# A change to a kernel

A Trainium2 kernel in raw Bass. Each change is traced through the code before it is run; then its result is given, and at the end why.

## The inputs

From the reference program:

~~~python
D_MODEL = 1024
BATCH = 1
SEQ = 512
DEPTH = 1
CHUNK = 64
N_META = 16
EPS = 1e-6
POOL_GROUPS = 4
POOL_WINDOWS = (2, 4, 8, 16)
POOL_WIDTH = D_MODEL // 4
POOL_GDIM = POOL_WIDTH // POOL_GROUPS
CONV_WIDTH = D_MODEL // 4
CONV_KSIZE = 31
FOX_HEADS = 8
FOX_HEAD_DIM = 64
FOX_WIDTH = FOX_HEADS * FOX_HEAD_DIM
Q_BLOCK = 128
N_BRANCH = 3
IN_SPLITS = (POOL_WIDTH, CONV_WIDTH, CONV_WIDTH, FOX_WIDTH, FOX_WIDTH, FOX_WIDTH, FOX_HEADS, N_BRANCH * D_MODEL)
N_IN = sum(IN_SPLITS)
N_GROUPS = 4
EXPERTS_PER_GROUP = 4
N_EXPERTS = N_GROUPS * EXPERTS_PER_GROUP
TOP_K = 2
EXPERT_HIDDEN = D_MODEL // 4
DEPTH_2 = 2
HEAD_DIM = 64
N_HEADS = D_MODEL // HEAD_DIM
A_KV_HEADS = 4
CMP_BLOCK = 32
CMP_STRIDE = 16
CMP_HIDDEN = 256
SEL_BLOCK = 64
N_SELECT = 16
WINDOW_A = 512
QUERY_BLOCK = 128
B_KV_HEADS = 2
WINDOW_B = 128
N_A_LAYERS = max(1, DEPTH_2 // 2)
D_FF = 2816
CONV_WIDTH_2 = 3
ROPE_THETA = 10000.0
NEG = -1e30
FORCE = 1e6
A_IN_COLS = sum(A_SPLIT)
def setup_inputs(seed=0):
    out = dict(first_inputs(seed))
    for name, value in second_inputs(seed + 1).items():
        if name != "x":
            out[name + "_2"] = value
    return out
def setup_inputs(seed=0):
    import zlib
    import numpy as np
    out = dict(_drawn_inputs(seed))
    spreads = {}
    factors = {'pool_b': 4.098,
     'conv_b': 4.715,
     'conv_ln_g': 3.561,
     'conv_ln_b': 4.772,
     'router_g_b': 3.297,
     'router_e_b': 8.0,
     'norm_attn_2': 7.506,
     'norm_ffn_2': 2.764,
     'kv_norm_2': 8.0,
     'b_sinks_2': 20.997,
     'ffn_conv_b_2': 2.81,
     'final_norm_2': 8.075}
    for name, (base, spread) in spreads.items():
        noise = np.random.default_rng([zlib.crc32(name.encode()), seed]).standard_normal(out[name].shape)
        drawn = base * np.exp(spread * noise) if base else spread * noise
        out[name] = jnp.asarray(drawn.astype(out[name].dtype))
    for name, factor in factors.items():
        out[name] = (out[name] * factor).astype(out[name].dtype)
    return out
~~~

## The kernel

This version passes the check below. Parts that the changes do not touch are left out, as marked.

~~~python
from contextlib import ExitStack
import numpy as np
import concourse.bass as bass
from concourse import mybir
F32 = mybir.dt.float32
F32R = mybir.dt.float32r
ALU = mybir.AluOpType
ACT = mybir.ActivationFunctionType
AX = mybir.AxisListType.X
P = 128
D = 1024
C = D // P
SEQ, META = 512, 16
# ... lines 14 to 18 left out
NEG = -1e30
# ... lines 20 to 24 left out
N_EXP, EXP_HID = 16, 256
NH, A_G, B_G = 16, 4, 2
# ... lines 27 to 47 left out
PAIRED = PICKS * SEQ
TILES = PAIRED // P
CELLS = TILES + N_EXP - 1
M_HID, M_OUT = 4, 2
M_UNITS = CELLS * (M_HID + M_OUT)
# ... lines 53 to 55 left out
VECS = [("norm1", 8), ("norm2", 8), ("final1", 8), ("attn0", 8), ("ffn0", 8), ("kv", 8), ("attn1", 8), ("ffn1", 8),
        ("final2", 8), ("pool_b", 2), ("pool_s", 2), ("conv_b", 2), ("ln_g", 2), ("ln_b", 2), ("conv_w", 2 * KS),
        ("bforget", 1), ("fw0", 2 * FC * 4), ("fw1", 2 * FC * 4), ("sink", NH), ("rbias", N_GRP + N_EXP),
        ("prio", 4), ("eps", 1), ("one", 1), ("slot", TILES), ("bound", TILES - 1), ("expert", N_EXP - 1), ("cell", CELLS),
# ... lines 60 to 65 left out
CONSTS = [("ident", P), ("ones", P), ("rot", P), ("causal", P), ("band", 2 * P), ("poolw", 2 * P),
# ... lines 67 to 73 left out
STAGES = [("n1", 1), ("in1", 11), ("pool", 2), ("v1", 8), ("ln", 1), ("k1a", 1), ("lnv", 1), ("k1b", 3), ("ot1", 4), ("merge", 48), ("wo1", 8),
          ("n2", 1), ("router", 1), ("routerT", 1), ("xt", 2 * QT), ("rank", 1), ("gath", C), ("slots", 1), ("cells", 2 * CELLS), ("scat", C),
# ... lines 76 to 109 left out
PAIRS2 = NH // 2
BRANCHES = 3
NCP = NC + 1
BLOCKS = [(0, 0), (1, 0), (0, 1), (1, 1), (2, 0), (2, 1)]
STEPS = [(_x, _kt) for _x, (_b, _half) in enumerate(BLOCKS) for _kt in range(QT if _b else 1)]
LAST = [max(_i for _i, (_y, _kt) in enumerate(STEPS) if _y == _x) for _x in range(len(BLOCKS))]
MAXES = [(_t, _half, _b) for _t in reversed(range(QT)) for _half in range(2) for _b in (1, 2)]
N_STEPS, N_BLOCKS, N_MAXES = len(STEPS), len(BLOCKS), len(MAXES)
def sum_row(pair, half, b):
    return 32 * (pair % 4) + 8 * (pair // 4) + BRANCHES * half + b
def max_column(half, b):
    return (HD if half == 0 else 0) + (2 if b == 0 else b - 1)
def mask_column(half):
    return (HD if half == 0 else 0) + 32
def at(i, stride, base=0):
    return i * stride + base
# ... lines 126 to 136 left out
S0 = {_name: sum(list(SUMS.values())[:_i]) for _i, _name in enumerate(SUMS)}
ADD0 = {_name: _i * (C - 2) for _i, _name in enumerate(("n1", "n2", "nf0", "na1", "nf_1", "nfin"))}
def split_before(m):
# ... lines 140 to 142 left out
    return M_SPLIT * step - 1 + u - (u > M_HID) if m < M_UNITS - M_OUT else M_SPLIT * CELLS - 1 + (m == M_UNITS - 1) * 0
# ... lines 144 to 151 left out
def output_done(c):
    return M_UNITS if c == CELLS - 1 else 6 * c + 10
def hidden_result(c):
    return R["cells"] + (2 * c - 1 if c else 0)
def output_result(c):
    return R["cells"] + (2 * c + 2 if c < CELLS - 1 else 2 * CELLS - 1)
ROPE0 = {"rope2": 1, "q3": 13, "k3": 21}
DONE0 = {"fg": 0, "ln": 1, "router": 3, "nf1": 4, "ffn0": 6, "ffn1": 6 + FC}
def build(nc, stream, experts, x_in, vecs_in, consts_in, invcnt_in, iota_in, out):
    with ExitStack() as ctx:
        def sb(name, shape, dt=F32):
            return ctx.enter_context(nc.sbuf_tensor(name, shape, dt))
        def sem(name):
            return ctx.enter_context(nc.semaphore(name))
# ... lines 166 to 192 left out
        WSLOT = sb("slot_weight", [P, TILES, N_EXP])
        RSLOT = sb("slot_root", [P, TILES])
        TOKEN = sb("slot_token", [P, TILES])
        WALK = sb("cell_walk", [P, 2, CELLS + 1], mybir.dt.int32)
# ... lines 197 to 199 left out
        def over(name, shape, dt=F32, at=None):
            size = 4
            for s in shape[1:]:
                size *= s
            start = cursor[0] if at is None else at
            if at is None:
                cursor[0] += -(-size // 32) * 32
            assert start + size <= end_bytes, (name, start + size, end_bytes)
            return nc.alloc_sbuf_tensor_at(name, shape, dt, offset=arena_at + start)
        Q1 = over("q1", [P, 4, T1])
        K1 = over("k1", [P, 4, T1])
        V1 = over("v1", [P, QT + 1, FOX_W])
        nf_at = cursor[0]
        NF = over("neg_cum_logf", [P, FOX_H, T1], F32R)
        OT1 = over("o_tok1", [P, QT + 1, FOX_W])
        cursor[0] = nf_at
        apad = over("a_pad", [P, 2, 16 + T1])
        sum2 = over("sum2", [P, 2, 16 + T1])
        sum4 = over("sum4", [P, 2, 16 + T1])
        sum8 = over("sum8", [P, 16 + T1])
        glu = over("glu", [P, 2, KS - 1 + T1])
        sig = over("sig", [P, 2, T1])
        inv = over("inv_count", [P, 2, T1])
        def placed(name, offset, shape, dt=F32):
            return nc.alloc_sbuf_tensor_at(name, shape, dt, offset=offset)
        KB = 1024
        XG = placed("x_slots", arena_at, [P, TILES, D])
        XTH = placed("x_token_hi", arena_at + 32 * KB, [P, QT, D], F32R)
        XTL = placed("x_token_lo", arena_at + 48 * KB, [P, QT, D], F32R)
        GAT = placed("slot_of_token", arena_at + 64 * KB, [P, QT, PAIRED], F32R)
        YH = placed("y_slots_hi", arena_at, [P, TILES, D], F32R)
        Y = placed("y_slots", arena_at + 32 * KB, [P, TILES, D])
        YL = placed("y_slots_lo", arena_at + 32 * KB, [P, TILES, D], F32R)
# ... lines 233 to 235 left out
        XC = [placed("x_cell_even", ev_at, [P, 2, D], F32R), placed("x_cell_odd", arena_at + 80 * KB, [P, 2, D], F32R)]
# ... lines 237 to 258 left out
        CROSS = brief("crossings", [P, N_EXP - 1, TILES - 1])
        ORDER = brief("crossing_order", [P, N_EXP - 1])
        PAST = brief("experts_past", [P, CELLS, N_EXP - 1])
        CELL = brief("cell_of", [P, 2, CELLS])
        COMB = brief("comb_parts", [P, QT, FOUND], F32R)
        OWN = brief("slot_expert", [P, 2, TILES, N_EXP])
# ... lines 265 to 269 left out
        KS1 = over("keys_hi_twice", [P, 2, A_G, SEQ], F32R)
        KS2 = over("keys_lo_and_max", [P, 2, A_G, SEQ], F32R)
        BLK = [over("cmp_blocks_k", [P, CMP_B // 2, CMP_ROWS], at=ks1_at), over("cmp_blocks_v", [P, CMP_B // 2, CMP_ROWS], at=ks1_at + blk_bytes)]
        VV = over("values_and_ones", [P, 2, 2, QT, 3 * HD])
        KC1 = over("cmp_keys_hi_twice", [P, 2, 2, 32], F32R)
        KC2 = over("cmp_keys_lo_and_max", [P, 2, 2, 32], F32R)
        VC = over("cmp_values_and_ones", [P, 2, 3 * HD])
        roots_at = arena_at + cursor[0]
        COSR2 = over("cos_over_roots", [P, SEQ])
        SINR2 = over("sin_over_roots", [P, SEQ])
        GATES = over("gates", [P, SEQ])
        CHOOSE = over("choose_shares", [P, BRANCHES, P], F32R)
        IDA = over("ident_nsa", [P, P], F32R)
        CAUR = over("causal_nsa", [P, P], F32R)
        def in_lo(name, c, shape, dt=F32):
            return placed(name, lo_at + c * T1 * 4, shape, dt)
        EO = placed("kv_even_odd", lo_at, [P, 4, 2, SEQ // 2])
        PAIR = placed("kv_pairs", lo_at + 8 * KB, [P, 4, 2, SEQ // 2])
        HIDT = placed("cmp_hidden_rows", lo_at, [P, 2, CMP_HID])
        HIDC = placed("cmp_hidden", lo_at + 2 * KB, [P, 2, CMP_ROWS])
        KCMP = placed("k_cmp", lo_at + 3 * KB, [P, 2, 32])
        KF = in_lo("keys", 4, [P, 4, T1])
        Q2 = placed("queries", arena_at, [P, PAIRS2, T1])
# ... lines 293 to 298 left out
        QS = [lo_pair("q_parts_first", 0), lo_pair("q_parts_second", 4)] + [qs_ring[n % 3] for n in range(PAIRS2 - 2)]
        qm_ring = [two_of("q_and_max_a", x_at + 8 * KB, x_at + 10 * KB), two_of("q_and_max_b", x_at + 12 * KB, x_at + 14 * KB)]
        QM = [lo_pair("q_and_max_first", 2)] + [qm_ring[n % 2] for n in range(PAIRS2 - 1)]
        PT = placed("probs_turned", x_at + 16 * KB, [P, 4, SEQ])
# ... lines 303 to 311 left out
        Q3 = over("q3", [P, 8, SEQ])
        K3 = over("k3", [P, SEQ])
        V3 = over("v3", [P, QT, P])
        IDR = over("ident_r", [P, P], F32R)
        BANDR = over("band_r", [P, 2 * P], F32R)
        COSR = over("cos_over_root", [P, SEQ])
        SINR = over("sin_over_root", [P, SEQ])
        VFM = over("v_feature_major", [P, SEQ])
# ... lines 320 to 380 left out
        cmax_masked = sem("cmax_masked")
        cmax_read = sem("cmax_read")
        max_turned = sem("max_turned")
        max_rows = sem("max_rows")
        st_done = sem("st_done")
        exp_done = sem("exp_done")
        pv_done = sem("pv_done")
        o_kept = sem("o_kept")
        sum_moved = sem("sum_moved")
        inverted = sem("inverted")
        share_ready = sem("share_ready")
        share_hi = sem("share_hi")
        share_lo = sem("share_lo")
        spread_done = sem("spread_done")
# ... lines 395 to 419 left out
        def const(name, width=None, rows=P, start=0):
            a = C0[name] + start
            return consts[0:rows, a:a + (width if width else dict(CONSTS)[name])]
        def vec(name, i=0):
            return vecs[:, V0[name] + i:V0[name] + i + 1]
        ident = const("ident")
        def moe_slot(kind, s):
            base, more = {"raw": (raw, raw_more), "hi": (w_hi, w_hi_more), "lo": (w_lo, w_lo_more)}[kind]
            return base[:, s, :] if s < SLOTS else more[:, s - SLOTS, :]
# ... lines 429 to 471 left out
        def values(kind, i, n, width, j):
            half = ITEMS[kind][n][0]
            if kind == "fox":
                return V1[0:width, j, bass.ds(at(i, P, half * HD), HD)]
# ... lines 476 to 530 left out
        def _(sp):
# ... lines 532 to 549 left out
            for c in range(1, CELLS):
                before = sp.value_load(WALK[0:1, 1, c - 1:c], min_val=0, max_val=6 * (N_EXP - 1))
                now = sp.value_load(WALK[0:1, 1, c:c + 1], min_val=0, max_val=6 * (N_EXP - 1))
                for u in range(6):
# ... lines 554 to 556 left out
                    sp.dma_start(moe_slot("raw", m % M_SLOTS), experts[bass.ds((now if u < M_HID else before) + u, 1), :, :].rearrange("o p n -> p (o n)"))\
# ... lines 558 to 575 left out
            for p in range(PAIRS2):
                for x, (b, half) in enumerate(BLOCKS):
# ... lines 578 to 595 left out
        def _(pool):
# ... lines 597 to 604 left out
            for k in range(TILES):
                pool.memset(Y[:, k, :], 0.0).then_inc(y_zeroed, 1)
            pool.wait_ge(lin_done, L0["scat"] + C)
            pool.memset(VV[:, :, :, :, HD:2 * HD].rearrange("p b g t n -> p (b g t) n"), 1.0).then_inc(ones_set, 1)
            pool.memset(VC[:, :, HD:2 * HD], 1.0).then_inc(ones_set, 1)
            pool.wait_ge(unit_used, U["wo2"])
            pool.memset(SUMROWS[:, :], 1.0).then_inc(rows_set, 1)
            pool.memset(SHAREH[:, :].bitcast(F32), 0.0).then_inc(rows_set, 1)
            pool.memset(SHAREL[:, :].bitcast(F32), 0.0).then_inc(rows_set, 1)
            pool.wait_ge(oa_ready, PAIRS2)
            pool.memset(EV[:, :, 0:2], 0.0).then_inc(pads_zeroed, 1)
        @block.tensor
        def _(pe):
            def take_pair(r):
                if not isinstance(r, int) or r >= PAIRS:
                    pe.wait_ge(lin_free, r - (PAIRS - 1))
            def three(outs_, slot, k, moving, start, stop):
                for p, (wt, part) in enumerate(((w_hi, 0), (w_hi, 1), (w_lo, 0))):
                    for o, m in zip(outs_, moving):
                        last = pe.matmul(o, wt[:, slot, k * P:(k + 1) * P], m[part], start=start and p == 0, stop=stop and p == 2,
                                         skip_group_check=True)
# ... lines 626 to 632 left out
            def unit(n, slot, r, rslot, t, src, ready=None, chunks=range(KC), first=True, last=True, ends=True, late=False, marks=True):
# ... lines 634 to 637 left out
                for j, k in enumerate(chunks):
# ... lines 639 to 657 left out
            def turn(r, source, t):
                take_pair(r)
                tiles = token_tiles1() if t == T1 else [(P * i, 0, P * i, P) for i in range(QT)]
                for first, bank, col, rows in tiles:
                    mm = pe.transpose(pair(r)[0:rows, bank, col:col + P], source[:, first:first + rows], ident)
                mm.then_inc(lin_done, 1)
            def token_units(n0, r0, count, t, src, spare0, scaled0=None):
                for x, (c, turned_) in enumerate(turning_order(count)):
# ... lines 666 to 674 left out
            def norm_sum(stage, r, t, chunks=C):
                take_pair(r)
                for c in range(chunks):
                    s = SQ0[stage] + c
                    pe.wait_ge(sq_ready, s + 1)
                    for o, a in ((0, 0), (1, HALF)) if t == T1 else ((0, 0),):
                        w = HALF if t == T1 else T2
                        mm = pe.matmul(pair(r)[:, o, 0:w], const("ones"), SQ[:, s % 2, a:a + w],
                                       start=c == 0, stop=c == chunks - 1, skip_group_check=True)
                    mm.then_inc(sq_used, 1)
            def rotate(e, r, width=T2):
                take_pair(r)
                pe.matmul(pair(r)[:, 0, 0:width], const("rot"), staged(e, width), start=True, stop=True).then_inc(lin_done, 1)
# ... lines 688 to 703 left out
            def attention(kind, results):
                body, depth, lag = len(ITEMS[kind]), DEPTH[kind], LAG[kind]
                fox = kind == "fox"
                def step(i, n):
                    if exists(kind, i, n):
# ... lines 709 to 717 left out
                        if kind == "swa":
                            pe.matmul(scores(kind, n)[:, 0:keys], IDR[:, :], BANDR[:, 2 * P - keys:], start=True, stop=False,
                                      skip_group_check=True)
                        for c in range(0, keys, 512):
                            w = min(512, keys - c)
                            mm = pe.matmul(scores(kind, n)[:, c:c + w], q, k[:, c:c + w], start=kind != "swa", stop=kind != "fox",
                                           skip_group_check=kind in ("fox", "swa"))
                            if kind == "fox":
                                mm = pe.matmul(scores(kind, n)[:, c:c + w], ones2[:, :], NF[:, at(i, 2, ITEMS[kind][n][0]), c:c + w],
                                               start=False, stop=True, skip_group_check=True)
                        mm.then_inc(s_done, 1)
                    if exists(kind, i, n - lag):
                        a = number(kind, i, n - lag)
                        _, m = home(kind, i, n - lag)
# ... lines 732 to 734 left out
                        by = ident
# ... lines 736 to 738 left out
                        for col, width, dst, _ in key_tiles(kind, m):
# ... lines 740 to 744 left out
                    if exists(kind, i, n - lag - 1) and not (meta and exists(kind, i, n - lag)):
# ... lines 746 to 750 left out
                        def output(c, m, j, first, last):
                            _, width, src, tile = key_tiles(kind, m)[j]
# ... lines 753 to 771 left out
            def turn_outputs(r0, count, ot, t):
                for c in range(count):
                    take_pair(r0 + c)
                    if t == T1:
                        pe.transpose(pair(r0 + c)[:, 1, 0:META], ot[0:META, 0, c * P:(c + 1) * P], ident[0:META, 0:META])
                    for i in range(QT):
                        mm = pe.transpose(pair(r0 + c)[:, 0, i * P:(i + 1) * P], ot[:, i + (t == T1), c * P:(c + 1) * P], ident)
# ... lines 779 to 783 left out
            def gathered_sum(stage, t):
                take_pair(R[stage])
                for x in range(2):
# ... lines 787 to 790 left out
                    for o, a in ((0, 0), (1, HALF)) if t == T1 else ((0, 0),):
                        w = HALF if t == T1 else T2
                        mm = pe.matmul(pair(R[stage])[:, o, 0:w], const("ones"), SQ[:, x, a:a + w],
                                       start=x == 0, stop=x == 1, skip_group_check=True)
# ... lines 795 to 864 left out
            for i in range(QT):
                for part, x in enumerate((XH, XL)):
# ... lines 867 to 875 left out
            pe.matmul(pair(r)[:, 0, 0:QT * N_EXP], const("before"), MARK[:, :, :].rearrange("p t e -> p (t e)"), start=True, stop=False,
                      skip_group_check=True)
            sofar = SOFAR[:, :, :].rearrange("p t e -> p (t e)")
            pe.matmul(pair(r)[:, 0, 0:QT * N_EXP], const("ones"), sofar[:, 0:QT * N_EXP], start=False, stop=True, skip_group_check=True)
            pe.matmul(pair(r)[:, 1, 0:N_EXP], const("ones"), sofar[:, QT * N_EXP:], start=True, stop=True).then_inc(lin_done, 1)
            pe.wait_ge(gat_ready, QT)
            pe.wait_ge(lin_free, R["rank"])
            for c in range(C):
                r = R["gath"] + c
                take_pair(r)
                for i in range(QT):
                    for part, x in enumerate((XTH, XTL)):
                        for half in range(2):
                            mm = pe.matmul(pair(r)[:, half, :], x[:, i, c * P:(c + 1) * P], GAT[:, i, half * 512:(half + 1) * 512],
                                           start=i == 0 and part == 0, stop=i == QT - 1 and part == 1, skip_group_check=True)
# ... lines 891 to 894 left out
            for k in range(TILES):
                for i in range(QT):
                    mm = pe.matmul(pair(r)[:, 0, k * FOUND:(k + 1) * FOUND], GAT[:, i, k * P:(k + 1) * P], COMB[:, i, :], start=i == 0,
                                   stop=i == QT - 1, skip_group_check=True)
            mm.then_inc(lin_done, 1)
            def turn_hidden(c):
                pe.wait_ge(he_ready, c + 1)
                for j in range(2):
                    mm = pe.transpose(pair(hidden_result(c))[:, 1, j * P:(j + 1) * P], HE[:, c % 2, j * P:(j + 1) * P], ident)
                mm.then_inc(he_turned, 1)
            def cell_outputs(c):
# ... lines 906 to 911 left out
                for half in range(2):
                    mm = pe.matmul(pair(r)[:, half, :], HT[:, b, :], moe_slot("raw", s)[:, half * 512:(half + 1) * 512], start=True, stop=False,
                                   skip_group_check=True)
# ... lines 915 to 918 left out
                for p, (kind, hidden) in enumerate((("hi", HTH), ("hi", HTL), ("lo", HTH))):
                    for half in range(2):
                        mm = pe.matmul(pair(r)[:, half, :], hidden[:, b, :], moe_slot(kind, s)[:, half * 512:(half + 1) * 512],
                                       start=False, stop=p == 2, skip_group_check=True)
                mm.then_inc(m_used, 1)
            for c in range(CELLS):
                r, x = hidden_result(c), XC[c % 2]
                take_pair(r)
                pe.wait_ge(cell_x, c + 1)
                for u in range(M_HID):
# ... lines 929 to 931 left out
                    for k in range(2):
                        f = 2 * u + k
                        for p, (kind, part) in enumerate((("hi", 0), ("hi", 1), ("lo", 0))):
                            mm = pe.matmul(pair(r)[:, 0, :], x[:, part, f * P:(f + 1) * P], moe_slot(kind, s)[:, k * 512:(k + 1) * 512],
                                           start=f == 0 and p == 0, stop=f == C - 1 and p == 2, skip_group_check=True)
# ... lines 937 to 941 left out
            turn_hidden(CELLS - 1)
            cell_outputs(CELLS - 1)
            def spread(c, tiles):
                for k in tiles:
                    if c == 0 or c == 1 and k == TILES - 1:
                        pe.wait_ge(y_lo, k + 1)
                    for p, y in enumerate((YH, YL)):
                        mm = pe.matmul(pair(R["scat"] + c)[:, 0, :], y[:, k, c * P:(c + 1) * P], TOK[k // 4][:, k % 4, :], start=k == 0 and p == 0,
                                       stop=k == TILES - 1 and p == 1, skip_group_check=True)
                return mm
            pe.wait_ge(tok_ready, TILES)
            for c in range(2):
                take_pair(R["scat"] + c)
                spread(c, range(TILES - 1))
            for c in range(2):
                spread(c, [TILES - 1]).then_inc(lin_done, 1)
            for c in range(2, C):
                take_pair(R["scat"] + c)
                spread(c, range(TILES)).then_inc(lin_done, 1)
# ... lines 961 to 965 left out
            for o, sums in enumerate((SQ[:, 0, 0:T2], TS[:, 2, 0:T2])):
                pe.matmul(pair(R["nf1"])[:, o, 0:T2], const("ones"), sums, start=True, stop=True).then_inc(sq_used, 1)
# ... lines 968 to 972 left out
            def compress(kv, r, units):
                for u in units:
# ... lines 975 to 979 left out
                    for k in range(4):
                        mm = pe.matmul(pair(r)[0:CMP_ROWS, 0, 0:CMP_HID], BLK[kv][:, 4 * u + k, :], raw[:, n % SLOTS, k * CMP_HID:(k + 1) * CMP_HID],
                                       start=u == 0 and k == 0, stop=u == 3 and k == 3, skip_group_check=True)
                    mm.then_inc(unit_used, 1)
            def turn_compressed(kv, r, hidden):
                take_pair(r)
                pe.wait_ge(lin_free, hidden + 1)
                for j in range(2):
                    mm = pe.transpose(pair(r)[:, 0, j * CMP_ROWS:(j + 1) * CMP_ROWS], HIDT[0:CMP_ROWS, kv, j * P:(j + 1) * P], ident[0:CMP_ROWS, 0:CMP_ROWS])
# ... lines 989 to 996 left out
            for gp in range(2):
                for odd in range(2):
                    g = 2 * gp + odd
                    for j in range(2):
                        mm = pe.matmul(pair(r + 2)[:, 0, gp * NC:(gp + 1) * NC], const("w2k", P, start=(2 * j + odd) * P),
# ... lines 1002 to 1009 left out
            for g in range(A_G):
                for j in range(2):
                    mm = pe.matmul(pair(r + 6)[0:NC, 0, g * HD:(g + 1) * HD], HIDC[:, j, g * NC:(g + 1) * NC],
                                   const("w2v", HD, start=j * HD), start=j == 0, stop=j == 1)
# ... lines 1014 to 1034 left out
            def turn_max(n):
# ... lines 1036 to 1039 left out
                for t in range(QT):
                    mm = pe.transpose(PS[:, 7, t * P:(t + 1) * P], MAXT[:, t, :], ident)
                mm.then_inc(max_turned, 1)
            def scores_turned(p, i):
                x, kt = STEPS[i]
                b, half = BLOCKS[x]
# ... lines 1046 to 1048 left out
                if N_STEPS * p + i >= 2:
                    pe.wait_ge(exp_done, N_STEPS * p + i - 1)
                q0, s = P * kt, score_bank(i)
                qs, qm = QS[p][half][:, q0:SEQ], QM[p][half][:, q0:SEQ]
                if b == 0:
                    pe.matmul(s[0:NCP, :], KC1[:, half, p // 4, :], qs, start=True, stop=False, skip_group_check=True)
                    pe.matmul(s[0:NCP, :], KC2[:, half, p // 4, :], qm, start=False, stop=True, skip_group_check=True).then_inc(st_done, 1)
                    return
                g = 2 * (p // 4) + half
                pe.matmul(s[:, 0:SEQ - q0], KS1[:, b - 1, g, q0:q0 + P], qs, start=True, stop=False, skip_group_check=True)
                pe.matmul(s[:, 0:P], CAUR[:, :], IDA[:, :], start=False, stop=False, skip_group_check=True)
                pe.matmul(s[:, 0:SEQ - q0], KS2[:, b - 1, g, q0:q0 + P], qm, start=False, stop=True, skip_group_check=True).then_inc(st_done, 1)
            def outputs_turned(p, i):
                x, kt = STEPS[i]
                b, half = BLOCKS[x]
                done = N_BLOCKS * p + x
                pe.wait_ge(exp_done, N_STEPS * p + i + 1)
                if kt == 0 and done >= 2:
                    pe.wait_ge(o_kept, done - 1)
                probs = PT[:, (N_STEPS * p + i) % 4, 0:SEQ - P * kt]
                if b == 0:
                    mm = pe.matmul(out_bank(x)[:, :], VC[0:NC, p // 4, half * HD:half * HD + P], probs[0:NC, :], start=True, stop=True,
                                   skip_group_check=True)
                else:
                    mm = pe.matmul(out_bank(x)[:, P * kt:SEQ], VV[:, b - 1, p // 4, kt, half * HD:half * HD + P], probs, start=kt == 0,
                                   stop=kt == QT - 1, skip_group_check=True)
                mm.then_inc(pv_done, 1)
            def spread_share(p, b):
                pe.wait_ge(share_lo, p + 1)
                if b == 0:
                    pe.wait_ge(cmax_read, min(p + 3, PAIRS2))
                    if p:
                        pe.wait_ge(part_ready, BRANCHES * p)
                elif b == 1:
                    pe.wait_ge(max_rows, 2 * min(p + 3, PAIRS2))
# ... lines 1084 to 1087 left out
                for part, share in enumerate((SHAREH, SHAREL)):
# ... lines 1089 to 1103 left out
            for p in range(PAIRS2):
                for i in range(N_STEPS):
                    scores_turned(p, i)
                    if p + 1 < PAIRS2:
                        if i == 0:
                            find_cmp_max(p + 1)
                        for x in range(2 * i, min(2 * i + 2, N_MAXES)):
                            find_max(p + 1, x)
                        if i == 10:
                            turn_max(p + 1)
                    if p and 14 <= i < 14 + BRANCHES:
                        spread_share(p - 1, i - 14)
                    if i >= 2:
                        outputs_turned(p, i - 2)
                    elif p:
                        outputs_turned(p - 1, N_STEPS + i - 2)
            for i in range(N_STEPS - 2, N_STEPS):
                outputs_turned(PAIRS2 - 1, i)
            def late_chunks(c, first, last):
                n, r = U["wo2"] + c, R["wo2"] + c
                if r % PAIRS >= 2:
                    pe.wait_ge(o_kept, PAIRS2 * N_BLOCKS)
                unit(n, n % SLOTS, r, r % PAIRS, T2, lambda k: (o_hi(first + k, T2), o_lo(first + k, T2)), (oa_ready, first), range(first, last),
                     first=first == 0, last=last == C, ends=last == C, marks=last == C)
            for c in range(AHEAD):
                late_chunks(c, 0, C - 1)
                if c == 1:
                    for b in range(BRANCHES):
                        spread_share(PAIRS2 - 1, b)
            for c in range(AHEAD):
                late_chunks(c, C - 1, C)
            for c in range(AHEAD, C):
                n, r = U["wo2"] + c, R["wo2"] + c
                pe.wait_ge(o_kept, PAIRS2 * N_BLOCKS)
# ... lines 1138 to 1142 left out
            for x, n in enumerate((U["k3"], U["v3"])):
# ... lines 1144 to 1155 left out
        def _(act):
# ... lines 1157 to 1210 left out
            def token_results(n0, r0, l0, count, t, spare0, keep):
                for x, (c, turned_) in enumerate(turning_order(count)):
# ... lines 1213 to 1228 left out
            def attention(kind):
# ... lines 1230 to 1232 left out
                def step(i, n):
# ... lines 1234 to 1246 left out
                    if exists(kind, i, n - lag):
                        a = number(kind, i, n - lag)
                        _, m = home(kind, i, n - lag)
# ... lines 1250 to 1260 left out
                    if kind != "fox" and exists(kind, i, n - lag - 2):
# ... lines 1262 to 1265 left out
                        act.activation(HIDH[rows, bass.ds(col, P)], outs(kind, m)[rows, 0:P], ACT.Copy).then_inc(o_hi_ready, 1)
# ... lines 1267 to 1307 left out
            def rope_results(name, n0, count, scale_from, between=None):
# ... lines 1309 to 1313 left out
                for n, (c, turned_) in enumerate(order):
# ... lines 1315 to 1334 left out
            root("n1", R["n1"], T1, D)
# ... lines 1336 to 1411 left out
            root("n2", R["n2"], T2, D)
# ... lines 1413 to 1433 left out
            for c in range(C):
                alone(L0["gath"] + c)
                act.activation(XG[:, :, c * P:(c + 1) * P], pair(R["gath"] + c).rearrange("p a (k n) -> p (a k) n", k=4), ACT.Copy).then_inc(lin_free, 1)
            for m in range(4, 7):
                moe_high(m)
            tile_of = [None] * CELLS
            def cell_input(c):
# ... lines 1441 to 1444 left out
                else:
                    tile = tile_of[c] = act.value_load(WALK[0:1, 0, c:c + 1], min_val=0, max_val=TILES - 1)
# ... lines 1447 to 1450 left out
                act.activation(XC[c % 2][:, 0, :], XG[:, :, :].rearrange("p k n -> p (k n)")[:, bass.ds(tile * D, D)], ACT.Copy).then_inc(x_hi_ready, 1)
            def hidden_hi(c):
                act.wait_ge(he_turned, c + 1)
                if c > 1:
                    act.wait_ge(m_used, output_done(c - 2))
                tiles = pair(hidden_result(c))[:, 1, 0:EXP_HID]
                act.activation(HT[:, c % 2, :], tiles[:, 0:P], ACT.Copy).then_inc(ht_copied, 1)
                act.activation(HTH[:, c % 2, :], tiles[:, P:2 * P], ACT.Copy).then_inc(ht_hi, 1)
            def output_hi(k):
                act.wait_ge(y_added, k + N_EXP)
                act.activation(YH[:, k, :], Y[:, k, :], ACT.Copy).then_inc(y_hi, 1)
            cell_input(0)
            for c in range(CELLS):
                if c:
                    moe_high(6 * c + 1)
                    moe_high(6 * c + 2)
                    hidden_hi(c - 1)
                if c + 1 < CELLS:
                    cell_input(c + 1)
                for m in range(6 * c + 3, 6 * c + 5):
                    if c:
                        moe_high(m)
                act.wait_ge(m_used, hidden_done(c))
                if c == 0:
                    act.wait_ge(lin_free, R["slots"] + 1)
                    act.wait_ge(weights_placed, 1)
                tile = 0 if c == 0 else tile_of[c]
                if c > 1:
                    act.wait_ge(he_turned, c - 1)
                act.activation(HE[:, c % 2, :], pair(hidden_result(c))[:, 0, 0:EXP_HID], ACT.Silu, scale=RSLOT[:, bass.ds(tile, 1)])\
# ... lines 1481 to 1486 left out
            hidden_hi(CELLS - 1)
            output_hi(TILES - 2)
            output_hi(TILES - 1)
# ... lines 1490 to 1500 left out
            for c in range(4):
                r = R["kc"] + c if c < 2 else R["vc"] + c - 2
                if c == 2:
                    act.wait_ge(sq_used, S0["nf1"] + 2)
                    act.activation(TS[:, 2, 0:T2], pair(R["nf1"])[:, 0, :], ACT.Sqrt, bias=vec("eps"), scale=1.0 / D).then_inc(act_done, 1)
# ... lines 1506 to 1555 left out
            def queries_high(n):
# ... lines 1557 to 1560 left out
                if n >= 5:
                    act.wait_ge(st_done, N_STEPS * (n - 2))
                for half in range(2):
                    act.activation(QS[n][half][head_rows(half), :], queries_of(n, half), ACT.Copy).then_inc(qh_ready, 1)
            def max_queries_high(n, half):
                if n:
                    act.wait_ge(unit_used, U["wo2"])
                if n >= 3:
                    act.wait_ge(st_done, N_STEPS * (n - 1))
# ... lines 1570 to 1591 left out
            def exps(p, i):
                x, kt = STEPS[i]
                step = N_STEPS * p + i
                rows, width = (P if BLOCKS[x][0] else NC), SEQ - P * kt
# ... lines 1596 to 1598 left out
                act.activation(PT[0:rows, step % 4, 0:width], score_bank(i)[0:rows, 0:width], ACT.Exp).then_inc(exp_done, 1)
            def keep_outputs(p, x):
                b, half = BLOCKS[x]
                done = N_BLOCKS * p + x
                act.wait_ge(pv_done, N_STEPS * p + LAST[x] + 1)
# ... lines 1604 to 1609 left out
                else:
                    act.wait_ge(sum_moved, 16 * (N_BLOCKS * p + BLOCKS.index((b, 0)) + 1))
# ... lines 1612 to 1622 left out
            def output_parts(p):
                act.wait_ge(parts_added, 2 * (p + 1))
                act.activation(o_hi(p, SEQ), o_part(p, 0), ACT.Copy).then_inc(oa_hi, 1)
            for p in range(PAIRS2):
                for i in range(N_STEPS):
                    exps(p, i)
                    if i == 1 and p:
                        keep_outputs(p - 1, N_BLOCKS - 1)
                    for x in range(N_BLOCKS - 1):
                        if i == LAST[x] + 2:
                            keep_outputs(p, x)
                    if i == 4 and p + 2 < PAIRS2:
                        queries_high(p + 2)
                    if p + 1 < PAIRS2:
                        if i in (8, 9):
                            max_queries_high(p + 1, i - 8)
                        if i in (12, 13):
# ... lines 1640 to 1644 left out
            keep_outputs(PAIRS2 - 1, N_BLOCKS - 1)
            share_high(PAIRS2 - 1)
            output_parts(PAIRS2 - 1)
            residual("wo2", T2, "nf0", scaled=True)
            root("nf0", R["nf0"], T2, D)
            ffn(0)
            root("na1", R["na1"], T2, D)
# ... lines 1652 to 1671 left out
            root("nf_1", R["nf_1"], T2, D)
            ffn(1)
            root("nfin", R["nfin"], T2, D)
        @block.vector
        def _(dve):
# ... lines 1677 to 1751 left out
            def attention(kind):
                body, lag = len(ITEMS[kind]), LAG[kind]
                late = lag + (2 if kind == "fox" else 3)
                def step(i, n):
                    if exists(kind, i, n - late):
# ... lines 1757 to 1759 left out
                        if kind == "fox":
# ... lines 1761 to 1763 left out
                            dve.tensor_scalar(OT1[0:rows, t, bass.ds(at(c, P, half * HD), HD)], outs(kind, m)[0:rows, 0:HD],
                                              stat[0:rows, 2, m:m + 1], None, ALU.mult).then_inc(o_ready, 1)
                        else:
                            rows, col = out_place(kind, c, m)
                            dve.wait_ge(o_hi_ready, at(c, len(ITEMS[kind]), m + 1))
                            dve.tensor_tensor(HIDL[rows, bass.ds(col + low, P)], outs(kind, m)[rows, 0:P],
                                              HIDH[rows, bass.ds(col, P)].bitcast(F32), ALU.subtract).then_inc(o_ready, 1)
                    if exists(kind, i, n):
# ... lines 1772 to 1776 left out
                        own = s[:, keys - width:keys]
                        dve.wait_ge(s_done, a + 1)
                        if kind == "fox":
                            dve.tensor_tensor(own, own, const("causal", width), ALU.add).then_inc(masked, 1)
                        else:
                            dve.tensor_scalar(s[:, keys:keys + 1], vecs[:, bass.ds(at(i, 1, V0["sink"] + half * 8), 1)], vec("one"), None, ALU.mult)\
# ... lines 1783 to 1793 left out
                    if kind != "fox" and exists(kind, i, n - 2):
# ... lines 1795 to 1799 left out
                        dve.tensor_scalar(weights(m), ident, stat[:, 2, m:m + 1], None, ALU.mult)\
# ... lines 1801 to 1887 left out
            for c, (low_, high) in enumerate(((sum2[0:HD, 0, a:b], sum4[HD:P, 0, a:b]), (sum8[0:HD, a:b], sum2[HD:P, 1, a:b]))):
# ... lines 1889 to 1917 left out
            dve.tensor_copy(ones2[:, :], const("ones")).then_inc(dve_ready, 1)
# ... lines 1919 to 1941 left out
            with dve.Fori(0, 4) as i:
                for m in range(2):
# ... lines 1944 to 1955 left out
                    hi = HIDH[:, bass.ds(i * (2 * T1) + (C + m) * T1, T2)]
                    lo = HIDL[:, bass.ds(i * (2 * T1) + (low - (C - m) * T1), T2)]
# ... lines 1958 to 1967 left out
            dve.tensor_copy(IDM[:, :], ident).then_inc(ident_copied, 1)
# ... lines 1969 to 2015 left out
            for pick, top in enumerate((top1, top2)):
# ... lines 2017 to 2057 left out
            then(dve.tensor_tensor(CROSS[:, :, :], under[:, 1:N_EXP].unsqueeze(2).to_broadcast([P, inner, TILES - 1]),
                                   row("bound", TILES - 1).unsqueeze(1).to_broadcast([P, inner, TILES - 1]), ALU.is_ge))
            then(dve.tensor_reduce(ORDER[:, :], CROSS[:, :, :], AX, ALU.add))
            then(dve.tensor_tensor(ORDER[:, :], ORDER[:, :], row("expert", inner), ALU.add))
            then(dve.tensor_tensor(PAST[:, :, :], row("cell", CELLS).unsqueeze(2).to_broadcast([P, CELLS, inner]),
                                   ORDER[:, :].unsqueeze(1).to_broadcast([P, CELLS, inner]), ALU.is_gt))
            then(dve.tensor_reduce(CELL[:, 1, :], PAST[:, :, :], AX, ALU.add))
            then(dve.tensor_tensor(CELL[:, 0, :], row("cell", CELLS), CELL[:, 1, :], ALU.subtract))
            then(dve.tensor_scalar(CELL[:, 1, :], CELL[:, 1, :], 6.0, None, ALU.mult))
            dve.tensor_copy(WALK[:, :, 0:CELLS], CELL[:, :, :]).then_inc(walk_ready, 1)
            own, after = (OWN[:, k, :, :] for k in range(2))
            slot = row("slot", TILES).unsqueeze(2).to_broadcast([P, TILES, N_EXP])
            then(dve.tensor_tensor(own, slot, tiled(under, TILES), ALU.is_ge))
            then(dve.tensor_tensor(after, slot, tiled(upto, TILES), ALU.is_ge))
            then(dve.tensor_tensor(own, own, after, ALU.subtract))
            for m in range(4, 7):
                moe_low(m)
            def cell_input(c):
                tile = 0
                if c:
                    tile = tile_of[c] = dve.value_load(WALK[0:1, 0, c:c + 1], min_val=0, max_val=TILES - 1)
                dve.wait_ge(x_hi_ready, c + 1)
                dve.tensor_tensor(XC[c % 2][:, 1, :], XG[:, :, :].rearrange("p k n -> p (k n)")[:, bass.ds(tile * D, D)],
                                  XC[c % 2][:, 0, :].bitcast(F32), ALU.subtract).then_inc(cell_x, 1)
            tile_of = [0] * CELLS
            dve.wait_ge(lin_free, R["gath"] + C)
            cell_input(0)
            dve.wait_ge(lin_done, L0["slots"] + 1)
            found = pair(R["slots"])[:, 0, 0:TILES * FOUND].rearrange("p (k n) -> p k n", k=TILES)
            then(dve.tensor_copy(TOKEN[:, :], found[:, :, 2 * N_EXP]))
            then(dve.tensor_copy(after, found[:, :, 0:N_EXP]))
# ... lines 2089 to 2092 left out
            then(dve.tensor_tensor(own, own, after, ALU.mult))
            dve.tensor_tensor(WSLOT[:, :, :], own, RSLOT[:, :].unsqueeze(2).to_broadcast([P, TILES, N_EXP]), ALU.mult).then_inc(weights_placed, 1)
            dve.wait_ge(weights_placed, 1)
            def hidden_gate(c):
                dve.wait_ge(silu_done, c + 1)
                dve.scalar_tensor_tensor(out=HE[:, c % 2, :], in0=pair(hidden_result(c))[:, 0, EXP_HID:2 * EXP_HID],
                                         scalar=WSLOT[:, :, :].rearrange("p k e -> p (k e)")[:, bass.ds(tile_of[c] * (N_EXP - 1) + c, 1)],
# ... lines 2100 to 2106 left out
            def freed(c):
                dve.wait_ge(ht_ready, c + 1)
                dve.wait_ge(ht_copied, c + 1)
                dve.sem_inc(lin_free, 1)
            def output_add(c):
                dve.wait_ge(m_used, output_done(c))
                if c == 0:
                    dve.wait_ge(y_zeroed, TILES)
                else:
                    dve.wait_ge(y_added, c)
                y = Y[:, :, :].rearrange("p k n -> p (k n)")[:, bass.ds(tile_of[c] * D, D)]
                dve.tensor_tensor(y, y, pair(output_result(c)).rearrange("p a n -> p (a n)"), ALU.add).then_inc(y_added, 1)
                dve.wait_ge(y_added, c + 1)
                dve.sem_inc(lin_free, 1)
            def output_lo(k):
                dve.wait_ge(y_hi, k + 1)
                dve.tensor_tensor(YL[:, k, :], Y[:, k, :], YH[:, k, :].bitcast(F32), ALU.subtract).then_inc(y_lo, 1)
            def slot_tokens(k):
                dve.tensor_scalar(TOK[k // 4][:, k % 4, :], IOTA[:, 0:SEQ], TOKEN[:, k:k + 1], None, ALU.is_equal).then_inc(tok_ready, 1)
            for c in range(CELLS):
                if c:
                    moe_low(6 * c + 1)
                    moe_low(6 * c + 2)
                    hidden_lo(c - 1)
                    freed(c - 1)
                if c + 1 < CELLS:
                    cell_input(c + 1)
                if c:
                    moe_low(6 * c + 3)
                    moe_low(6 * c + 4)
                if c > 1:
                    output_add(c - 2)
                if c:
                    moe_low(6 * c + 5)
                hidden_gate(c)
                if c:
                    moe_low(6 * c + 6)
                if c >= N_EXP + 1:
                    output_lo(c - N_EXP - 1)
            hidden_lo(CELLS - 1)
            freed(CELLS - 1)
            dve.wait_ge(m_used, hidden_done(CELLS - 1))
            for k in range(TILES):
                slot_tokens(k)
            output_add(CELLS - 2)
            output_lo(TILES - 2)
            output_add(CELLS - 1)
            output_lo(TILES - 1)
            moe_ahead[0] = False
            def next_input(c):
                if c:
                    add_both(c - 1)
                dve.wait_ge(lin_free, R["scat"] + c + 1)
# ... lines 2160 to 2186 left out
            dve.scalar_tensor_tensor(out=TS[:, 0, 0:T2], in0=pair(R["nf1"])[:, 1, :], scalar=1.0 / D, in1=root1, op0=ALU.mult, op1=ALU.mult)\
# ... lines 2188 to 2217 left out
            then(dve.tensor_tensor(COSR2[:, :], const("cosq"), both, ALU.mult))
            then(dve.tensor_tensor(SINR2[:, :], const("sinq"), both, ALU.mult))
# ... lines 2220 to 2227 left out
            def ident_columns(half, column, count, shape):
                a = C0["ident"] + column
                ap = consts[other_rows(half), a:a + count]
                return ap.unsqueeze(1).to_broadcast(shape)
            for half in range(2):
                rows = other_rows(half)
                for b in (1, 2):
                    dve.tensor_copy(KS2[rows, b - 1, half:A_G:2, :], ident_columns(half, max_column(half, b), 1, [HD, 2, SEQ]))
                dve.tensor_tensor(KC2[rows, half, :, :], ident_columns(half, max_column(half, 0), 1, [HD, 2, NCP]),
                                  ident_columns(half, mask_column(half), NCP, [HD, 2, NCP]), ALU.add)
            dve.memset(KCMP[:, :, NC:NCP], 0.0)
            dve.tensor_copy(IDA[:, :], ident)
            dve.tensor_copy(CAUR[:, :], const("causal"))
            dve.memset(AFTER[:, 0:SEQ - P], 0.0)
            dve.tensor_copy(AFTER[:, SEQ - P:], const("causal"))
            then(dve.memset(MAXT[:, :, :], 0.0))
            for half in range(2):
                a = mask_column(half)
                ins = dve.tensor_scalar(MAXT[:, :, a:a + NC], const("cmask").rearrange("p (t n) -> p t n", t=QT), -2.0, None, ALU.mult)
                if half == 0:
# ... lines 2248 to 2255 left out
            cosc, sinc = (const(x).unsqueeze(1).to_broadcast([P, 2, NC]) for x in ("cosc", "sinc"))
# ... lines 2257 to 2271 left out
            def read_cmp_max(n):
# ... lines 2273 to 2276 left out
                seen = const("cmask").rearrange("p (t n) -> p t n", t=QT).unsqueeze(1).to_broadcast([P, 2, QT, NC])
# ... lines 2278 to 2316 left out
            def share_low(p):
                if p:
                    dve.wait_ge(spread_done, BRANCHES * p)
                first = C0["ident"] + sum_row(p, 0, 0)
# ... lines 2321 to 2337 left out
            for p in range(PAIRS2):
                if p + 1 < PAIRS2:
# ... lines 2340 to 2344 left out
                if p + 2 < PAIRS2:
# ... lines 2346 to 2350 left out
            shares(PAIRS2 - 1)
            share_low(PAIRS2 - 1)
            weigh_parts(PAIRS2 - 1)
            output_low(PAIRS2 - 1)
# ... lines 2355 to 2358 left out
            dve.tensor_tensor(COSR[:, :], const("cosq"), TS[:, 2, 0:T2], ALU.mult).then_inc(mask_ready, 1)
            dve.tensor_tensor(SINR[:, :], const("sinq"), TS[:, 2, 0:T2], ALU.mult).then_inc(mask_ready, 1)
            zero_other_heads()
            dve.tensor_copy(IDR[:, :], ident).then_inc(mask_ready, 1)
            dve.tensor_copy(BANDR[:, :], const("band")).then_inc(mask_ready, 1)
# ... lines 2364 to 2398 left out
def lay_stream(a):
# ... lines 2400 to 2410 left out
    q = q.reshape(D, 2, 2, 4, HD).transpose(0, 1, 3, 2, 4).reshape(D, D)
    gates = np.zeros((D, P), np.float32)
    for pair in range(PAIRS2):
# ... lines 2414 to 2420 left out
    wo = np.asarray(a["a_w_out_2"])[0].reshape(2, 2, 4, HD, D).transpose(0, 2, 1, 3, 4).reshape(D, D)
    seq += [units_of(x) for x in (ks, kw, q, wo)]
    def ffn(layer):
        w = units_of(np.asarray(a["ffn_w_in_2"])[layer]).reshape(2, FC, P, UNIT).transpose(1, 0, 2, 3).reshape(-1, P, UNIT)
        o = np.zeros((3 * UNIT, D), np.float32)
# ... lines 2426 to 2429 left out
    q = np.asarray(a["b_w_q_2"])[0].reshape(D, B_G, 8, HD).transpose(0, 2, 1, 3).reshape(D, D)
    wo = np.asarray(a["b_w_out_2"])[0].reshape(B_G, 8, HD, D).transpose(1, 0, 2, 3).reshape(D, D)
# ... lines 2432 to 2459 left out
    for pair in range(PAIRS2):
# ... lines 2461 to 2467 left out
def lay_consts(a):
# ... lines 2469 to 2476 left out
    causal = np.where(j <= i, 0.0, NEG)
# ... lines 2478 to 2520 left out
~~~

## The check

Each version is built for the chip and then run in the instruction-level simulator with its race detector on. The run must end, and the outputs must be finite and agree with the reference within bounds. A version can fail by a data race, a semaphore race, a deadlock, NaN or inf, wrong values, a read of memory that it has not written, or a refusal by the build. The simulator fills memory that was never written with NaN and refuses most reads of bytes that still belong to an earlier tile.

## Change 1, to the kernel above

~~~diff
--- before.py
+++ after.py
@@ -114,7 +114,10 @@
 STEPS = [(_x, _kt) for _x, (_b, _half) in enumerate(BLOCKS) for _kt in range(QT if _b else 1)]
 LAST = [max(_i for _i, (_y, _kt) in enumerate(STEPS) if _y == _x) for _x in range(len(BLOCKS))]
 MAXES = [(_t, _half, _b) for _t in reversed(range(QT)) for _half in range(2) for _b in (1, 2)]
+LATE = 3
 N_STEPS, N_BLOCKS, N_MAXES = len(STEPS), len(BLOCKS), len(MAXES)
+def cut_before(pair, i):
+    return sum(BLOCKS[x][0] > 0 for x, _ in STEPS) * pair + sum(BLOCKS[x][0] > 0 for x, _ in STEPS[:i])
 def sum_row(pair, half, b):
     return 32 * (pair % 4) + 8 * (pair // 4) + BRANCHES * half + b
 def max_column(half, b):
@@ -279,8 +282,6 @@
         SINR2 = over("sin_over_roots", [P, SEQ])
         GATES = over("gates", [P, SEQ])
         CHOOSE = over("choose_shares", [P, BRANCHES, P], F32R)
-        IDA = over("ident_nsa", [P, P], F32R)
-        CAUR = over("causal_nsa", [P, P], F32R)
         def in_lo(name, c, shape, dt=F32):
             return placed(name, lo_at + c * T1 * 4, shape, dt)
         EO = placed("kv_even_odd", lo_at, [P, 4, 2, SEQ // 2])
@@ -385,6 +386,7 @@
         st_done = sem("st_done")
         exp_done = sem("exp_done")
         pv_done = sem("pv_done")
+        future_cut = sem("future_cut")
         o_kept = sem("o_kept")
         sum_moved = sem("sum_moved")
         inverted = sem("inverted")
@@ -611,6 +613,12 @@
             pool.memset(SUMROWS[:, :], 1.0).then_inc(rows_set, 1)
             pool.memset(SHAREH[:, :].bitcast(F32), 0.0).then_inc(rows_set, 1)
             pool.memset(SHAREL[:, :].bitcast(F32), 0.0).then_inc(rows_set, 1)
+            for p in range(PAIRS2):
+                for i, (x, kt) in enumerate(STEPS):
+                    if BLOCKS[x][0]:
+                        own = PT[:, (N_STEPS * p + i) % 4, 0:P]
+                        pool.wait_ge(exp_done, N_STEPS * p + i + 1)
+                        pool.affine_select(own, own, [[1, P]], ALU.is_ge, 0.0, base=0, channel_multiplier=-1).then_inc(future_cut, 1)
             pool.wait_ge(oa_ready, PAIRS2)
             pool.memset(EV[:, :, 0:2], 0.0).then_inc(pads_zeroed, 1)
         @block.tensor
@@ -1056,13 +1064,15 @@
                     return
                 g = 2 * (p // 4) + half
                 pe.matmul(s[:, 0:SEQ - q0], KS1[:, b - 1, g, q0:q0 + P], qs, start=True, stop=False, skip_group_check=True)
-                pe.matmul(s[:, 0:P], CAUR[:, :], IDA[:, :], start=False, stop=False, skip_group_check=True)
                 pe.matmul(s[:, 0:SEQ - q0], KS2[:, b - 1, g, q0:q0 + P], qm, start=False, stop=True, skip_group_check=True).then_inc(st_done, 1)
             def outputs_turned(p, i):
                 x, kt = STEPS[i]
                 b, half = BLOCKS[x]
                 done = N_BLOCKS * p + x
-                pe.wait_ge(exp_done, N_STEPS * p + i + 1)
+                if b:
+                    pe.wait_ge(future_cut, cut_before(p, i) + 1)
+                else:
+                    pe.wait_ge(exp_done, N_STEPS * p + i + 1)
                 if kt == 0 and done >= 2:
                     pe.wait_ge(o_kept, done - 1)
                 probs = PT[:, (N_STEPS * p + i) % 4, 0:SEQ - P * kt]
@@ -1113,11 +1123,11 @@
                             turn_max(p + 1)
                     if p and 14 <= i < 14 + BRANCHES:
                         spread_share(p - 1, i - 14)
-                    if i >= 2:
-                        outputs_turned(p, i - 2)
+                    if i >= LATE:
+                        outputs_turned(p, i - LATE)
                     elif p:
-                        outputs_turned(p - 1, N_STEPS + i - 2)
-            for i in range(N_STEPS - 2, N_STEPS):
+                        outputs_turned(p - 1, N_STEPS + i - LATE)
+            for i in range(N_STEPS - LATE, N_STEPS):
                 outputs_turned(PAIRS2 - 1, i)
             def late_chunks(c, first, last):
                 n, r = U["wo2"] + c, R["wo2"] + c
@@ -1626,10 +1636,10 @@
             for p in range(PAIRS2):
                 for i in range(N_STEPS):
                     exps(p, i)
-                    if i == 1 and p:
+                    if i == LATE - 1 and p:
                         keep_outputs(p - 1, N_BLOCKS - 1)
                     for x in range(N_BLOCKS - 1):
-                        if i == LAST[x] + 2:
+                        if i == LAST[x] + LATE:
                             keep_outputs(p, x)
                     if i == 4 and p + 2 < PAIRS2:
                         queries_high(p + 2)
@@ -2236,8 +2246,6 @@
                 dve.tensor_tensor(KC2[rows, half, :, :], ident_columns(half, max_column(half, 0), 1, [HD, 2, NCP]),
                                   ident_columns(half, mask_column(half), NCP, [HD, 2, NCP]), ALU.add)
             dve.memset(KCMP[:, :, NC:NCP], 0.0)
-            dve.tensor_copy(IDA[:, :], ident)
-            dve.tensor_copy(CAUR[:, :], const("causal"))
             dve.memset(AFTER[:, 0:SEQ - P], 0.0)
             dve.tensor_copy(AFTER[:, SEQ - P:], const("causal"))
             then(dve.memset(MAXT[:, :, :], 0.0))
~~~

### Trace

1. Hunks in order, without judgement.
 - Constants: adds `LATE = 3` and `cut_before(pair, i)`.
 - Allocation: removes `IDA` and `CAUR`, both F32R [P, P].
 - Semaphores: adds `future_cut`.
 - Pool: one in-place `affine_select` per step with b > 0, on `PT[:, step % 4, 0:P]`.
 - PE scores: the matmul that added the causal term is gone.
 - PE outputs: the wait becomes `future_cut` for b > 0 and stays `exp_done` for b = 0.
 - PE loop and tail: `outputs_turned` runs 3 steps behind instead of 2.
 - ACT: `keep_outputs` moves by one step.
 - DVE: the two copies that filled `IDA` and `CAUR` are gone.

2. Step table. `BLOCKS` gives one step for b = 0 and four otherwise: step 0 is x=0, 1-4 are x=1, 5 is x=2, 6-9 are x=3, 10-13 are x=4, 14-17 are x=5. So N_STEPS = 18 and LAST = [0, 4, 5, 9, 13, 17]. `cut_before(0,1)` = 0, so the first wait is for 1. `cut_before(0,6)` = 4, wait 5. `cut_before(1,1)` = 16, wait 17. `cut_before(7,17)` = 112 + 15, wait 128. Pool increments 16 times per pair, 128 in all, in the same order. The counts match.

3. Does the select cut the same cells? The removed product was `CAUR.T @ IDA`, so cell [key m, query n] received `causal[n, m]`, which is `np.where(j <= i, 0.0, NEG)`: kept when m <= n. The new condition is 0 - partition + column >= 0, so column n >= partition m is kept and the rest becomes 0.0. Exp of about -1e30 was 0 as well. Key tile kt starts at `q0 = P * kt` and the query columns start at the same q0, so only columns 0:P are on the diagonal; later columns are all past. The orientation is right.

4. Is the row sum still right? `VV` is "values_and_ones", with 1.0 in columns HD:2*HD, and its matmul reads the same `probs`. Both numerator and sum therefore see the cut cells as zero. Correct.

5. Operand legality. `own` is SBUF, default F32, [128, 128], as input and output. Pool may not touch PSUM, and this does not. The matmul still reads F32 `PT` against F32 `VV`. Nothing printed conflicts.

6. Does Pool order its access? It waits `exp_done >= 18p+i+1`, the completion of that very exponential. PE reads after `future_cut`; columns P: come from ACT and are covered through Pool's own wait. Successive Pool instructions are no barrier between Q7 cores, per the Trainium skill's GPSIMD reference. Here each core rewrites its own 16 partitions in place, whose data came from ACT, and each instruction's increment waits for all eight cores. That hazard does not arise.

7. Slot reuse. Step 4 writes slot 0, as step 0 did; step 5 reuses slot 1, which Pool edited at step 1. The wait before `exps` is in a left-out line, so its threshold is not visible. For four slots it needs the output matmul of step s-4. That matmul itself waited for the cut, so a wait on `pv_done` of that step covers Pool too. No printed line lowers the ring below four slots, and outputs three behind leave at most steps s-3 to s live.

8. Can PE, ACT and Pool block each other? PE at s issues scores s, whose wait is `exp_done >= s-1`, meaning exp s-2 is done. Exp s-2 needs output s-6, which was issued in PE trip s-3. PE then issues output s-3, which needs cut s-3, which needs exp s-3. Exp s needs output s-4, issued in PE trip s-1. At s = 4: output 0 is issued in trip 3, then exp 4 follows. No cycle. At the seam, trips 0, 1, 2 of pair p issue outputs 15, 16, 17 of p-1. The tail issues steps 15-17 of the last pair. All 144 outputs are issued once, in order.

9. Does `keep_outputs` match? The trips are LAST[x] + 3 = 3, 7, 8, 12, 16 for x = 0..4, all below 18, and x = 5 goes to trip 2 of the next pair. It comes before x = 0 in trip 3, so order holds. Trip 7 needs the output of step 4, which PE issues in trip 7 after scores 7, needing only exp 5. PE output of x = 3, step 6, is issued in trip 9 and waits for x = 1, kept in ACT trip 7. Output step 1 of pair p, in PE trip 4, waits `o_kept >= 6p`, met by ACT trip 2. The last `keep_outputs(PAIRS2 - 1, 5)` stays after the loop. No cycle.

10. Do the interleaved maxima and shares stall now? Output 17 of p-1 comes after `find_max(p+1, 4)` and 5 in PE trip 2, one trip later than before. If DVE waited for that pair's last sum before reading those maxima, a cycle would form. The bodies of `find_max` and the DVE pair loop are left out, so this cannot be settled. `spread_share(p-1)` stays at trips 14 to 16, well after ACT trip 2.

11. Pool's place in its program. The loop follows `wait_ge(unit_used, U["wo2"])`. The printed pair loop on PE calls no `unit`, and `late_chunks`, the first wo2 use, follows it, so the units before wo2 are issued before the pair loop. Pool can reach its first cut. Pool's later `oa_ready` wait is after all cuts, and the PE pair loop needs no later Pool work.

12. Removed tensors. Neither copy carried an increment, so no printed count changes. The arena cursor only shrinks, and `roots_at` is taken before the pair. `AFTER` still copies `const("causal")` for the maxima. No printed line names `IDA` or `CAUR` any more; left-out lines cannot be checked. The score group keeps start on the first matmul and stop on the `KS2` one, on the same columns, so accumulation stays whole.

13. Can the exponential overflow? Future cells now enter `ACT.Exp` unmasked, while the subtracted maximum comes from the maxima path whose masks `AFTER` and `cmask` remain. For query 0 only key 0 is allowed, so a future score may exceed the maximum; above about 88 the fp32 result is inf. `norm_attn_2` is scaled by 7.506, which makes wide scores plausible. Its base and the key norm handling are not printed. The select replaces such a cell by 0.0 instead of multiplying, so no NaN follows; only a finite check on the intermediate write would object. This stays a real, unproved risk.

14. Weighing. Mask, counts, slot lifetime and queue order close. The riskiest new access is Pool's in-place edit of `PT`, closed by `pool.wait_ge(exp_done, ...)` before it and `pe.wait_ge(future_cut, cut_before(p, i) + 1)` after it. Residual risks, in order, are inf on the way from an unmasked exponential and a stall in the unseen maxima order. The forecast is that the version passes, with moderate confidence.

Verdict before the run: it passes the check (chance of passing: 66 in 100).

### Result

The version produced NaN or inf.

~~~text
NonfiniteError: dt.float32@psum_set+1024:[[4096, 128], [1, 512]]_acted has 77 nonfinite elements, 0.11749267578125%
~~~

## Trying a fix

Step 13 found it: an unmasked future score overflows `ACT.Exp`. The `_acted` name marks the activation result from `psum_set+1024`; 77 of 128 x 512 cells are 0.1175%, the full width of a kt = 0 step. The select must precede the exponential, with `NEG`.

~~~diff
--- before.py
+++ after.py
@@ -388,4 +388,5 @@
         pv_done = sem("pv_done")
         future_cut = sem("future_cut")
+        scores_copied = sem("scores_copied")
         o_kept = sem("o_kept")
         sum_moved = sem("sum_moved")
@@ -618,6 +619,6 @@
                     if BLOCKS[x][0]:
                         own = PT[:, (N_STEPS * p + i) % 4, 0:P]
-                        pool.wait_ge(exp_done, N_STEPS * p + i + 1)
-                        pool.affine_select(own, own, [[1, P]], ALU.is_ge, 0.0, base=0, channel_multiplier=-1).then_inc(future_cut, 1)
+                        pool.wait_ge(scores_copied, cut_before(p, i) + 1)
+                        pool.affine_select(own, own, [[1, P]], ALU.is_ge, NEG, base=0, channel_multiplier=-1).then_inc(future_cut, 1)
             pool.wait_ge(oa_ready, PAIRS2)
             pool.memset(EV[:, :, 0:2], 0.0).then_inc(pads_zeroed, 1)
@@ -1070,8 +1071,5 @@
                 b, half = BLOCKS[x]
                 done = N_BLOCKS * p + x
-                if b:
-                    pe.wait_ge(future_cut, cut_before(p, i) + 1)
-                else:
-                    pe.wait_ge(exp_done, N_STEPS * p + i + 1)
+                pe.wait_ge(exp_done, N_STEPS * p + i + 1)
                 if kt == 0 and done >= 2:
                     pe.wait_ge(o_kept, done - 1)
@@ -1607,5 +1605,13 @@
                 if step >= 4:
                     act.wait_ge(pv_done, step - 3)
-                act.activation(PT[0:rows, step % 4, 0:width], score_bank(i)[0:rows, 0:width], ACT.Exp).then_inc(exp_done, 1)
+                if BLOCKS[x][0]:
+                    own = PT[:, step % 4, 0:P]
+                    act.activation(own, score_bank(i)[:, 0:P], ACT.Copy).then_inc(scores_copied, 1)
+                    if width > P:
+                        act.activation(PT[:, step % 4, P:width], score_bank(i)[:, P:width], ACT.Exp)
+                    act.wait_ge(future_cut, cut_before(p, i) + 1)
+                    act.activation(own, own, ACT.Exp).then_inc(exp_done, 1)
+                else:
+                    act.activation(PT[0:rows, step % 4, 0:width], score_bank(i)[0:rows, 0:width], ACT.Exp).then_inc(exp_done, 1)
             def keep_outputs(p, x):
                 b, half = BLOCKS[x]
~~~

Every future score is replaced by `NEG` before `ACT.Exp`, so it becomes zero as in the kernel before the change. Copies and cuts both count 128, and `exp_done` still counts once per step. Pool waits only for the copy, so the exchange between ACT and Pool cannot close a cycle. The select itself may not have run before the first fault stopped the check, and the unseen maxima order with `LATE` = 3 remains the main risk. Chance of passing: 77 in 100.

The patched version passed the check.

The patched version passed, so the masked exponential is finite there and the kept `LATE = 3` closes no cycle in this check; it was not run on a chip. The patch cures the fault. It gives up the cut after the exponential: ACT makes an extra copy and waits for Pool at each step with b > 0. "The select must precede the exponential" is too strong: a finite cap on the scores before it would also bound them.

## Why change 1 failed

The check fails a version for inf in an activation's own result (the `_acted` of the message), even where a later instruction would replace the cell. Before the change, `pe.matmul(s[:, 0:P], CAUR[:, :], IDA[:, :], ...)` added -1e30 to each future cell ahead of `ACT.Exp`. The lines that take the maximum entering through `KS2` and `qm` are left out. `AFTER`, which holds `const("causal")`, points to a maximum over allowed keys only, and such a maximum does not bound a future key's score.

On a chip, inf would be produced too. Whether any survives depends on `affine_select` truly selecting; not run.

The trace in hindsight. Step 13 reached the cause, then set it aside with "only a finite check on the intermediate write would object", although the stated check fails a version for NaN or inf. Step 14 ranked it a residual risk and forecast a pass. What was left untested was how wide the scores are. The printed `factors` give `norm_attn_2` 7.506, and query 0 has one allowed key against 127 future ones in its tile, over 16 heads. With its base and any norm on the keys not printed, the printed text did not rule out an excess above 88, and a single one fails the check.

Step 13's claim that the select replaces the cell, so that "no NaN follows", rests on no printed line or page.

The recounts in steps 2, 8 and 9 hold: 16 cuts per pair, 128 in all, `o_kept` at 6p, trips 3, 7, 8, 12, 16. The stall that step 10 could not settle did not occur: the patched version keeps outputs three steps behind and passed.

To carry over. When a mask moves from before an exponential to after it, check what bounds the masked cells' scores: a maximum taken over allowed cells only does not, and with widely scaled inputs the exponential can overflow before the cut.
